# A change to a kernel

A Trainium2 kernel in raw Bass. Each change is traced through the code before it is run; then its result is given, and at the end why.

## The inputs

From the reference program:

~~~python
D_MODEL = 1024
BATCH = 1
SEQ = 256
DEPTH = 1
A_HEADS = 8
A_HEAD_DIM = 64
A_WIDTH = A_HEADS * A_HEAD_DIM
MOBA_BLOCK = 256
MOBA_TOPK = 3
MOBA_QCHUNK = 128
M_HEADS = 4
M_HEAD_DIM = 128
M_WIDTH = M_HEADS * M_HEAD_DIM
M_CONV = 4
M_CHUNK = 64
N_EXPERTS = 32
TOP_K = 4
D_FF = 1024
SWIGLU_LIMIT = 7.0
SWIGLU_ALPHA = 1.702
MOE_BLOCK = 256
ROPE_THETA = 10000.0
EPS = 1e-6
NEG = -1e30
IN_SIZES = (A_WIDTH, A_WIDTH, A_WIDTH, M_WIDTH, M_WIDTH, M_WIDTH, M_WIDTH, M_HEADS, M_HEADS, D_MODEL, D_MODEL)
IN_SPLITS = tuple(sum(IN_SIZES[:i + 1]) for i in range(len(IN_SIZES) - 1))
IN_COLS = sum(IN_SIZES)
kernel_name = 'hybrid_moba_mlstm_moe_block'
_drawn_inputs = setup_inputs
def setup_inputs(seed: int = 0) -> dict:
    key = jax.random.key(seed)
    ks = jax.random.split(key, 18)
    f32 = jnp.float32
    L = DEPTH
    def nrm(k, shape, scale):
        return jax.random.normal(k, shape, f32) * scale
    return {
        'x': nrm(ks[0], (BATCH, SEQ, D_MODEL), 1.0),
        'norm_mix_w': 1.0 + nrm(ks[1], (L, D_MODEL), 0.02),
        'w_in': nrm(ks[2], (L, D_MODEL, IN_COLS), D_MODEL ** -0.5),
        'm_conv_w': nrm(ks[3], (L, M_CONV, 2 * M_WIDTH), M_CONV ** -0.5),
        'm_conv_b': nrm(ks[4], (L, 2 * M_WIDTH), 0.01),
        'm_gate_bias': jnp.concatenate([nrm(ks[5], (L, M_HEADS), 0.1),
                                        3.0 + 3.0 * jax.random.uniform(ks[6], (L, M_HEADS), f32)], axis=-1),
        'm_head_norm_w': 1.0 + nrm(ks[7], (L, M_WIDTH), 0.02),
        'w_branch': nrm(ks[8], (L, A_WIDTH + M_WIDTH, D_MODEL), A_WIDTH ** -0.5),
        'w_out': nrm(ks[9], (L, D_MODEL, D_MODEL), D_MODEL ** -0.5),
        'norm_ffn_w': 1.0 + nrm(ks[10], (L, D_MODEL), 0.02),
        'w_router': nrm(ks[11], (L, D_MODEL, N_EXPERTS), D_MODEL ** -0.5),
        'b_router': nrm(ks[12], (L, N_EXPERTS), 0.01),
        'w_mlp1': nrm(ks[13], (L, N_EXPERTS, D_MODEL, 2 * D_FF), D_MODEL ** -0.5),
        'b_mlp1': nrm(ks[14], (L, N_EXPERTS, 2 * D_FF), 0.01),
        'w_mlp2': nrm(ks[15], (L, N_EXPERTS, D_FF, D_MODEL), D_FF ** -0.5),
        'b_mlp2': nrm(ks[16], (L, N_EXPERTS, D_MODEL), 0.01),
        'norm_final_w': 1.0 + nrm(ks[17], (D_MODEL,), 0.02),
    }
def setup_inputs(seed=0):
    import zlib
    import numpy as np
    out = dict(_drawn_inputs(seed))
    spreads = {}
    factors = {'m_conv_b': 3.531,
     'm_head_norm_w': 2.82,
     'b_mlp1': 8.0,
     'b_mlp2': 8.0,
     'norm_final_w': 2.869}
    for name, (base, spread) in spreads.items():
        noise = np.random.default_rng([zlib.crc32(name.encode()), seed]).standard_normal(out[name].shape)
        drawn = base * np.exp(spread * noise) if base else spread * noise
        out[name] = __import__('jax').numpy.asarray(drawn.astype(out[name].dtype))
    for name, factor in factors.items():
        out[name] = (out[name] * factor).astype(out[name].dtype)
    return out
~~~

## The kernel

This version passes the check below. Parts that the changes do not touch are left out, as marked.

~~~python
from contextlib import ExitStack
import numpy as np
import concourse.bass as bass
from concourse import mybir
F32 = mybir.dt.float32
F32R = mybir.dt.float32r
BF16 = mybir.dt.bfloat16
I32 = mybir.dt.int32
ALU = mybir.AluOpType
ACT = mybir.ActivationFunctionType
AX = mybir.AxisListType.X
P = 128
S = 256
TT = S // P
D = 1024
KB = D // P
AH, ADH = 8, 64
# ... lines 18 to 21 left out
E = 32
TOPK = 4
FF = 1024
C = 64
NR = S // C
# ... lines 27 to 29 left out
PIECES = 3
EPS = 1e-6
NEG = -1e30
N = 512
# ... lines 34 to 38 left out
SLOT = 2 * FF
EARLY = 1
RING = 12
HALF = SLOT // N
# ... lines 43 to 54 left out
ROWS = 4
# ... lines 56 to 60 left out
K_ID, K_LOWER, K_ONES, K_IOTA, K_ROW, K_FOLD = 0, 128, 256, 384, 640, 674
K_COS, K_SIN, K_MASK, K_MASKT, K_SEL, K_END = 706, 834, 898, 1026, 1154, 1666
# ... lines 63 to 103 left out
def build(nc, x, norm_mix_w, w_in, m_conv_w, m_conv_b, m_gate_bias, m_head_norm_w, w_branch, w_out,
          norm_ffn_w, w_router, b_router, w_mlp1, b_mlp1, w_mlp2, b_mlp2, norm_final_w, table, out):
    with ExitStack() as ctx:
# ... lines 107 to 113 left out
        cst = sb("cst", [P, K_END])
# ... lines 115 to 191 left out
        lg = sb("lg", [P, TT, 5, E])
        wfc = sb("wfc", [P, 2, ROWS])
        gate3 = nc.alloc_sbuf_tensor_at("gate_pieces", [P, TT, E + 1, PIECES], BF16, offset=lg_at)
        gate_rest = nc.alloc_sbuf_tensor_at("gate_rest", [P, TT, E + 1], F32, offset=lg_at + 512)
        mx8 = sb("mx8", [P, TT, 16])
        pos = sb("pos", [P, TT, E + 1])
        gate = sb("gate", [P, TT, E + 1])
        cnt = sb("cnt", [1, 5, E])
        first_item = sb("first_item", [1, E + 1], I32)
        item_expert = sb("item_expert", [1, ITEMS + 1], I32)
        item_sum = sb("item_sum", [1, ITEMS + 1])
        b1p = sb("b1p", [PIECES * E, 2 * FF], BF16)
        row_of = sb("row_of", [PIECES * E, C], BF16)
# ... lines 205 to 220 left out
        xgT = moe[:, 0:N].rearrange("p (j g s) -> p j g s", j=4, g=2)
        xg = moe[:, N:2 * N]
# ... lines 223 to 229 left out
        B = [ctx.enter_context(nc.psum_tensor(f"bank{i}", [P, N], F32)) for i in range(8)]
# ... lines 231 to 265 left out
        logits_done, router = sem("logits_done"), sem("router")
        rexp = sem("router_exp")
# ... lines 268 to 272 left out
        row_ready, biased = sem("bias_row_ready"), sem("biased")
        onehot, gath, xg_out, xg_turned, xg_ready = (sem("onehot"), sem("gathered"), sem("xg_out"), sem("xg_turned"),
                                                      sem("xg_ready"))
# ... lines 276 to 281 left out
        rope_step, router_step = sem("rope_step"), sem("router_step")
        count_step = sem("count_step")
# ... lines 284 to 286 left out
        ident = cst[:, K_ID:K_ID + P]
# ... lines 288 to 306 left out
        def _(sp):
            for t in range(TT):
                sp.dma_start(xs[:, t, :], x[0, t * P:(t + 1) * P, :]).then_inc(s_x, 16)
            sp.dma_start(cst[:, K_ID:K_ID + P], table[:, K_ID:K_ID + P]).then_inc(s_ident, 16)
            for u in range(Q_BRANCH):
                if u == 3:
                    sp.dma_start(cst[:, K_ID + P:K_END], table[:, K_ID + P:K_END]).then_inc(s_cst, 16)
                if u == 5:
                    sp.dma_start(wr[:, :, :], w_router[0].rearrange("(k p) n -> p k n", p=P)).then_inc(s_wr, 16)
                    sp.dma_start(brt[:, :], b_router[0:1, :].broadcast_to([P, E])).then_inc(s_wr, 16)
                if u == MIX_RING:
                    sp.dma_start(wfc[:, :, :], norm_ffn_w[0].rearrange("(g q j) -> q g j", g=2, j=ROWS)).then_inc(s_wfc, 16)
# ... lines 319 to 321 left out
                src = w_in2[k0:k0 + HALF * P, c:c + N].rearrange("(k p) n -> p k n", p=P)
                sp.dma_start(raw(u), src).then_inc(landed[slot_of(u)], 16)
# ... lines 324 to 326 left out
            for j in range(4):
                n, br = j // 2, 1 - j % 2
                sp.wait_ge(slots_used, Q_BRANCH + j - MIX_RING + 1)
                src = w_branch2[br * 4 * P:(br + 1) * 4 * P, n * N:(n + 1) * N].rearrange("(k p) n -> p k n", p=P)
                sp.dma_start(raw(Q_BRANCH + j), src).then_inc(landed[slot_of(Q_BRANCH + j)], 16)
            for j in range(4):
                n, half = j // 2, j % 2
# ... lines 334 to 337 left out
                src = w_out2[half * 4 * P:(half + 1) * 4 * P, n * N:(n + 1) * N].rearrange("(k p) n -> p k n", p=P)
                sp.dma_start(raw(Q_OUT + j), src).then_inc(landed[slot_of(Q_OUT + j)], 16)
            def load(e, i, place, pieces=1):
                if i < 4:
                    g, half = i // 2, i % 2
                    src = w_mlp1[0, e, g * N:(g + 1) * N, :].rearrange("(p s) n -> p (s n)", s=ROWS)
                    src = src[:, half * 2 * SLOT:(half + 1) * 2 * SLOT]
                else:
                    src = w_mlp2[0, e].rearrange("(p s) n -> p (s n)", s=2 * ROWS)[:, (i - 4) * 2 * SLOT:(i - 3) * 2 * SLOT]
# ... lines 347 to 352 left out
                elif pieces == 2:
                    at = [0, SLOT, SLOT + FF, 2 * SLOT] if i in half_landed else [0, SLOT, 2 * SLOT]
                    for a, b, done in zip(at, at[1:], (place_landed[place], piece_landed[i], half_landed.get(i))):
                        sp.dma_start(places[place].rearrange("p a n -> p (a n)")[:, a:b], src[:, a:b]).then_inc(done, 16)
                elif place is None:
                    sp.dma_start(once[:, :, :].rearrange("p a n -> p (a n)"), src).then_inc(once_landed, 16)
                else:
                    sp.dma_start(places[place].rearrange("p a n -> p (a n)"), src).then_inc(place_landed[place], 16)
            def wait_freed(after, i):
                sp.wait_ge(slots_used, after * PER_EXPERT + (Q_MOE - PER_EXPERT + 2 * i + 2))
            def load_quad(e, g, place):
                if g < 2:
                    src = w_mlp1[0, e, g * N:(g + 1) * N, :].rearrange("(p s) n -> p (s n)", s=ROWS)
                else:
                    src = w_mlp2[0, e].rearrange("(p s) n -> p (s n)", s=2 * ROWS)
                sp.dma_start(quads[place].rearrange("p a n -> p (a n)"), src).then_inc(place_landed[place], 16)
            sp.wait_ge(p_turned, AH)
            load(0, 0, 0)
            def load_half(e, i, place, k):
                if i < 4:
                    src = w_mlp1[0, e, i // 2 * N:(i // 2 + 1) * N, :].rearrange("(p s) n -> p (s n)", s=ROWS)
                    at = (i % 2 * 2 + k) * SLOT
                else:
                    src, at = w_mlp2[0, e].rearrange("(p s) n -> p (s n)", s=2 * ROWS), ((i - 4) * 2 + k) * SLOT
                sp.dma_start(places[place][:, k, :], src[:, at:at + SLOT]).then_inc(place_landed[place], 16)
# ... lines 378 to 463 left out
        def _(act):
# ... lines 465 to 477 left out
            def take(name, outs, func=ACT.Copy):
                n = SLICES.index(name)
                act.wait_ge(slots_used, 2 * n + 2)
                for j in range(2):
                    src = B[2 * (n % 2) + j][:, :]
                    dst = outs(j)
                    if len(dst.shape) == 3:
                        src = src.rearrange("p (a b) -> p a b", a=dst.shape[1])
                    nc.scalar.activation(dst, src, func).then_inc(taken[name], 1)
            def split(*units):
                for u in units:
# ... lines 489 to 492 left out
                    nc.scalar.activation(hi_flat(u), ring[:, slot_of(u), :], ACT.Copy).then_inc(hi_ready, 1)
# ... lines 494 to 499 left out
            nc.scalar.activation(xn[:, 1, :], xs[:, 1, :], ACT.Copy, scale=st[:, 7:8]).then_inc(xn_ready, 1)
# ... lines 501 to 509 left out
            nc.scalar.activation(wgh, wgate[:, :, :].rearrange("p k (g m) -> p k g m", g=2), ACT.Copy).then_inc(gate_hi, 1)
            split(2, 3)
            act.wait_ge(s_cst, 16)
            nc.scalar.activation(sel2[:, :], cst[0:64, K_SEL:K_SEL + MH * P], ACT.Copy).then_inc(sel_ready, 1)
            split(4)
            act.wait_ge(grow, 4)
            nc.scalar.activation(gr[:, 3, :], gr[:, 2, :], ACT.Exp, scale=-1.0).then_inc(gexp, 1)
# ... lines 517 to 539 left out
            for g in range(2):
                act.dma_start(b2t[g * C:g * C + E, :], b_mlp2[0, :, g * N:(g + 1) * N]).then_inc(b2_in, 16)
# ... lines 542 to 546 left out
            for h in range(MH):
                off = B[4 + h // 2][:, (h % 2) * S + P:(h % 2) * S + 2 * P]
                for b, (src, s0) in enumerate(((dg[:, 2 * h, :], 0), (off, 0), (dg[:, 2 * h + 1, :], 1))):
                    nc.scalar.activation(wm[:, h, b, :], src, ACT.Exp, bias=gcol[:, 0, s0, h:h + 1]).then_inc(wexp, 1)
# ... lines 551 to 562 left out
            def softmax(h):
# ... lines 564 to 566 left out
                for t in range(TT):
                    lo, hi = (0, P) if t == 0 else (P, 3 * P)
                    nc.scalar.activation(ps[:, h % 4, lo:hi], B[4 + h % 4][:, lo:hi], ACT.Exp,
                                         bias=am[:, h, 1, t:t + 1], scale=ADH ** -0.5,
                                         accum_out=am[:, h, 2, t:t + 1]).then_inc(probs, 1)
            def take_pT(h):
# ... lines 573 to 575 left out
                nc.scalar.activation(pt[:, h % 4, :], B[4 + h % 4][:, 0:3 * P], ACT.Copy).then_inc(pT_ready, 1)
# ... lines 577 to 588 left out
            for part in range(PIECES):
                act.dma_start(b1raw[part * E:(part + 1) * E, :], b_mlp1[0]).then_inc(b1_in, 16)
            act.dma_start(wfin[:, :], norm_final_w.rearrange("(a d) -> a d", a=1).broadcast_to([P, D])).then_inc(s_small2, 16)
# ... lines 592 to 601 left out
            def b1_piece(part, ready):
                act.wait_ge(b1_step, ready)
                rows_of = slice(0, (PIECES, 2, 1)[part] * E)
                nc.scalar.activation(b1p[rows_of, :], b1raw[rows_of, :], ACT.Copy).then_inc(b1_ready, 1)
            def merged_hi(t, n):
                act.wait_ge(mg_turned, 2 * n + t + 1)
                nc.scalar.activation(mhi[t][n][:, :, :], B[4 + 2 * t + n][:, :].rearrange("p (k s) -> p k s", k=4),
                                     ACT.Copy).then_inc(mgT_ready, 1)
# ... lines 610 to 613 left out
            def take_xT(t, n):
                act.wait_ge(xT_turned, 4 + 2 * n + t + 1)
                nc.scalar.activation(xnT[:, 4 * n:4 * n + 4, t * P:(t + 1) * P],
                                     B[4 + 2 * t + n][:, :].rearrange("p (k s) -> p k s", k=4), ACT.Copy).then_inc(xT_odd, 1)
            def ffn_root(t):
                act.wait_ge(sumsq, TT + TT + t + 1)
                act.wait_ge(meansq, TT + t + 1)
                nc.scalar.activation(st[:, 4 + t:5 + t], st[:, 9 + 2 * t:10 + 2 * t], ACT.Sqrt, scale=1.0 / D,
                                     bias=st[:, 2 + t:3 + t]).then_inc(root, 1)
# ... lines 623 to 634 left out
            act.wait_ge(b1_ready, PIECES)
            take_xT(0, 0)
            take_xT(1, 0)
            act.wait_ge(sumsq, TT + 2)
            square(0, 1)
            ffn_root(0)
            take_xT(0, 1)
# ... lines 642 to 660 stand in the diff
                nc.scalar.activation(sig, B[4][:, :], ACT.Sigmoid, scale=ALPHA).then_inc(sig_ready, 1)
                take_xg(i + 2)
                act.wait_ge(turned_b, i + 1)
                nc.scalar.activation(actT[:, 2:4, :], B[4][:, 0:2 * P].rearrange("p (j c) -> p j c", j=2), ACT.Copy)\
                  .then_inc(actT_b, 1)
                act.wait_ge(gate_summed, i + 1)
                act.wait_ge(slots_used, i * PER_EXPERT + (Q_MOE + PER_EXPERT))
                nc.scalar.activation(y_hi[:, :], B[7][:, :], ACT.Copy, scale=slot_gate[:, 0:1]).then_inc(yh_ready, 1)
# ... lines 669 to 673 left out
            def final_root(t):
                act.wait_ge(meansq, 2 * TT + t + 1)
                nc.scalar.activation(st[:, 4 + t:5 + t], st[:, 9 + 2 * t:10 + 2 * t], ACT.Sqrt, scale=1.0 / D,
                                     bias=st[:, 2 + t:3 + t]).then_inc(root, 1)
# ... lines 678 to 685 left out
        def _(pe):
            mm = nc.tensor.matmul
            tables = cst[:, K_LOWER:K_LOWER + S]
            def keep_warm(n, table, idle=B[7][:, 0:S]):
                for _ in range(n):
                    mm(idle, table[:, 0:P], table[:, 0:S], start=True, stop=True)
            def turn():
                pe.wait_ge(xn_ready, TT)
                for k in range(KB):
                    for t in range(TT):
                        last = nc.tensor.transpose(B[4 + k // 2][:, (k % 2) * S + t * P:(k % 2) * S + (t + 1) * P],
                                                   xn[:, t, k * P:(k + 1) * P], ident)
                    if k % 2:
                        last.then_inc(xT_turned, 1)
            def turn_x(t, n):
                pe.wait_ge(resid, 2 * n + t + 1)
                for k in range(4 * n, 4 * n + 4):
                    last = nc.tensor.transpose(B[4 + 2 * t + n][:, (k % 4) * P:(k % 4 + 1) * P],
                                               xs[:, t, k * P:(k + 1) * P], ident)
                last.then_inc(xT_turned, 1)
            def project(n, between=None):
                if n >= 2:
                    pe.wait_ge(taken[SLICES[n - 2]], 2)
                for u in (2 * n, 2 * n + 1):
                    w_hi, w_lo = by_k(hi_flat(u)), by_k(lo_flat(u))
                    for part, (w, x) in enumerate(((w_hi, xhi), (w_hi, xlo), (w_lo, xhi))):
# ... lines 712 to 720 left out
                        for j in range(2):
                            bank = B[2 * (n % 2) + j]
                            first, end = part == 0 and u % 2 == 0, part == 2 and u % 2 == 1
                            if n < 2:
                                for f in range(2):
                                    for k in range(HALF):
                                        last = mm(bank[:, f * S:(f + 1) * S],
                                                  w[:, k, (2 * j + f) * P:(2 * j + f + 1) * P],
                                                  x[:, (u % 2) * HALF + k, :], start=(first and f == 0 and k == 0),
                                                  stop=(end and k == HALF - 1), skip_group_check=True)
# ... lines 731 to 744 left out
            nc.tensor.transpose(B[0][:, 0:60], rows[:, :], ident[0:60, 0:60]).then_inc(rows_turned, 1)
# ... lines 746 to 778 left out
            for h in range(MH):
# ... lines 780 to 783 left out
                mm(o[:, S:S + MDH + 1], wm[:, h, 2, :], vaug[:, 1, h, :], start=False, stop=True).then_inc(mpv, 1)
# ... lines 785 to 895 left out
            for c in range(2 * TT):
# ... lines 897 to 900 left out
                halves = (range(0, 4), range(4, KB))
                steps = [(part, half) for half in halves for part in range(3)] if t else [(part, range(KB)) for part in range(3)]
                for part, ks in steps:
# ... lines 904 to 909 left out
                    for k in ks:
# ... lines 911 to 923 left out
                        last = mm(B[(c + 2) % 4][:, :], y[:, k % 4, :], w[:, k % 4, :],
                                  start=(part == 0 and k == 0), stop=(part == 2 and k == KB - 1))
# ... lines 926 to 941 left out
            sel = [lg[:, t, 1, :] for t in range(TT)]
            lower = cst[:, K_LOWER:K_LOWER + P]
            pe.wait_ge(chosen, 1)
            mm(B[6][:, 0:E], lower, sel[0], start=True, stop=True).then_inc(ranked, 1)
            mm(B[7][:, 0:E], ones, sel[0], start=True, stop=False)
            pe.wait_ge(chosen, 2)
            mm(B[7][:, 0:E], lower, sel[1], start=False, stop=True).then_inc(ranked, 1)
            mm(B[4][0:1, 0:E], ones[:, 0:1], sel[0], start=True, stop=False)
            mm(B[4][0:1, 0:E], ones[:, 0:1], sel[1], start=False, stop=True).then_inc(ranked, 1)
            def gather(ready):
                for t in range(TT):
                    pe.wait_ge(onehot, ready - 1 + t)
                    for g in range(2):
                        last = mm(B[6][g * C:(g + 1) * C, :], oneh[:, t, :], xs[:, t, g * N:(g + 1) * N],
                                  start=(t == 0), stop=(t == TT - 1), skip_group_check=True)
                last.then_inc(gath, 1)
            def turn_router_gates(ready):
                pe.wait_ge(gated_ready, ready)
                for t in range(TT):
                    last = nc.tensor.transpose(B[7][:, t * P:(t + 1) * P], gated[:, t, :], ident)
                last.then_inc(gt_turned, 1)
            def turn_gates(ready):
                pe.wait_ge(gated_ready, ready)
                wide = P + TT * PIECES
                for t in range(TT):
# ... lines 967 to 973 stand in the diff
            def scatter_b2():
                for t in range(TT):
                    for g in range(2):
                        for c in range(2):
                            o = c * C
                            mm(B[2 * t + g][o:o + C, :], gatedT[g * C:(g + 1) * C, t * P + o:t * P + o + C],
                               b2t[g * C:(g + 1) * C, :], start=False, stop=False, skip_group_check=True)
            def scatter(y, done=None):
                for t in range(TT):
                    for g in range(2):
                        last = mm(B[2 * t + g][:, :], ohT[g * C:(g + 1) * C, t, :], y[g * C:(g + 1) * C, :],
                                  start=False, stop=False, skip_group_check=True)
                    if done:
                        last.then_inc(done, 1)
# ... lines 988 to 994 stand in the diff
            pe.sem_inc(yh_ready, 1)
            pe.sem_inc(yl_ready, 1)
            pe.wait_ge(b1_ready, PIECES)
            pe.wait_ge(gated_zero, 3)
            landing = landings()
            def chunks(e):
# ... lines 1001 to 1016 left out
                        else:
                            past = [n for p, n in filter(None, landing[:CHUNKS * ((q + 1) * ROUND + c)]) if p == place]
                            assert 0 < need <= past[-1]
                    held.append((places[place_of(CHUNKS * (ROUND + c) + i)], place_landed[place],
                                 r * (16 * step) + 16 * (last - step * len(at))))
                return held
# ... lines 1023 to 1044 stand in the diff
                        pe.wait_ge(opened, 2 * TT)
                        scatter(y_hi)
                        scatter(y_lo)
                    if c == 2:
                        turn_gates(3 * i + 5)
                    pe.wait_ge(held[c][1], held[c][2])
                    mlp1(2 * c, 0)
                    mlp1(2 * c, 1).then_inc(slots_used, 1)
                    if c in in_pieces:
                        pe.wait_ge(*in_pieces[c])
                    mlp1(2 * c + 1, 0)
                    mlp1(2 * c + 1, 1).then_inc(slots_used, 1)
                pe.wait_ge(held[3][1], held[3][2])
                mlp1(KB - 2, 0)
                mlp1(KB - 1, 0).then_inc(glu_done, 1)
                if 3 in in_pieces:
                    pe.wait_ge(*in_pieces[3])
                mlp1(KB - 2, 1)
                if 3 in in_halves:
                    pe.wait_ge(*in_halves[3])
                mlp1(KB - 1, 1).then_inc(slots_used, 2)
                gather(2 * i + 4)
                pe.wait_ge(gT_ready, i + 2)
                for j in range(4):
                    if j % 2 == 0:
                        pe.wait_ge(act_ready, 2 * i + j // 2 + 1)
                    last = nc.tensor.transpose(B[7 if j < 2 else 4][:, (j % 2) * P:(j % 2 + 1) * P],
                                               actv[:, j * P:(j + 1) * P], ident)
# ... lines 1073 to 1075 left out
                turn_rows(i + 2)
                pe.wait_ge(actT_a, i + 1)
                for h in range(2):
                    pe.wait_ge(held[4 + h][1], held[4 + h][2])
                    for j in range(4):
# ... lines 1081 to 1086 left out
                        for g in range(2):
                            last = mm(B[7][g * C:(g + 1) * C, :], actT[:, j, h * C:(h + 1) * C],
                                      held[4 + h][0][:, j // 2, (j % 2) * D + g * N:(j % 2) * D + (g + 1) * N],
                                      start=(j == 0 and h == 0), stop=(j == 3 and h == 1), skip_group_check=True)
# ... lines 1091 to 1093 left out
            last_first = pe.value_load(first_item[0:1, E - 1:E], min_val=1, max_val=ITEMS - 1)
            items = pe.value_load(first_item[0:1, E:E + 1], min_val=1, max_val=ITEMS - 1)
            def experts(r, held):
                after = pe.value_load(first_item[0:1, bass.ds(r * ROUND + 1, 1)], min_val=1, max_val=ITEMS - 1)
                for c in range(1, ROUND + 1):
                    first = after
                    after = pe.value_load(first_item[0:1, bass.ds(r * ROUND + (c + 1), 1)], min_val=1, max_val=ITEMS - 1)
# ... lines 1101 to 1120 left out
        def _(dve):
# ... lines 1122 to 1124 left out
            v.tensor_tensor_reduce(xn[:, 0, :], xs[:, 0, :], xs[:, 0, :], 1.0, 0.0, ALU.mult, ALU.add,
                                   st[:, 0:1]).then_inc(sumsq, 1)
            dve.wait_ge(sumsq, TT)
            v.tensor_scalar(st[:, 2:2 + TT], st[:, 0:TT], 1.0 / D, EPS, ALU.mult, ALU.add).then_inc(meansq, TT)
            dve.wait_ge(root, TT)
            v.reciprocal(st[:, 6:6 + TT], st[:, 4:4 + TT]).then_inc(rstd, TT)
# ... lines 1131 to 1140 left out
            for k in range(4):
                dve.wait_ge(xT_turned, k // 2 + 1)
                src = B[4 + k // 2][:, (k % 2) * S:(k % 2 + 1) * S]
                v.tensor_scalar(xhi[:, k, :], src, wcol(NORM_MIX + k), None, ALU.mult).then_inc(xh_even, 1)
            for half in range(2):
                for k in range(4 * half, 4 * half + 4):
# ... lines 1147 to 1150 left out
                    src = B[4 + k // 2][:, (k % 2) * S:(k % 2 + 1) * S]
                    v.scalar_tensor_tensor(out=xlo[:, k, :], in0=src, scalar=wcol(NORM_MIX + k),
                                           in1=xhi[:, k, :].bitcast(F32), op0=ALU.mult, op1=ALU.subtract).then_inc(xlow, 1)
# ... lines 1154 to 1164 left out
            v.scalar_tensor_tensor(out=gr[:, 0, :], in0=B[4][0:MH, 0:S], scalar=gbias[:, 0:1], in1=gr[:, 3, :],
                                   op0=ALU.add, op1=ALU.add).then_inc(grow, 1)
            v.scalar_tensor_tensor(out=gr[:, 1, :], in0=gr[:, 1, :], scalar=gbias[:, 1:2], in1=gr[:, 2, :],
                                   op0=ALU.add, op1=ALU.add).then_inc(grow, 1)
# ... lines 1169 to 1174 left out
            v.tensor_scalar(gr[:, 3, :], gr[:, 3, :], 1.0, None, ALU.add).then_inc(grow, 1)
            dve.wait_ge(gexp, 2)
            v.scalar_tensor_tensor(out=gr[:, 4, :], in0=gr[:, 1, :], scalar=0.0, in1=gr[:, 3, :],
                                   op0=ALU.min, op1=ALU.subtract).then_inc(grow, 1)
            dve.wait_ge(grow, 6)
            v.tensor_tensor_scan(gr[:, 2, :], gr[:, 4, :], gr[:, 4, :], 0.0, ALU.add, ALU.bypass).then_inc(grow, 1)
            dve.wait_ge(grow, 7)
            v.tensor_tensor(gr[:, 5, :], gr[:, 0, :], gr[:, 2, :], ALU.subtract).then_inc(grow, 1)
            dve.wait_ge(grow, 8)
            v.tensor_tensor_scan(gr[:, 4, :], gr[:, 5, :], gr[:, 5, :], 0.0, ALU.max, ALU.bypass).then_inc(grow, 1)
            dve.wait_ge(grow, 9)
            v.tensor_scalar(m2[0:MH, :], gr[:, 4, :], -1.0, None, ALU.mult).then_inc(grow, 1)
            v.scalar_tensor_tensor(out=gr[:, 7, :], in0=gr[:, 2, :], scalar=-1.0, in1=gr[:, 4, :],
                                   op0=ALU.mult, op1=ALU.subtract).then_inc(grow, 1)
            dve.wait_ge(grow, 10)
            v.scalar_tensor_tensor(out=m2[32:32 + MH, :], in0=gr[:, 4, :], scalar=-1.0, in1=m2[0:MH, :].bitcast(F32),
                                   op0=ALU.mult, op1=ALU.subtract).then_inc(grow, 1)
            lows(4)
            def convolve(g):
                dve.wait_ge(tap, MH * (g + 1))
                for j in range(CONV - 2, -1, -1):
                    for b in range(MH * g, MH * (g + 1)):
# ... lines 1197 to 1199 left out
                        v.scalar_tensor_tensor(out=mqk[:, b, :], in0=pre[:, b, j:j + S], scalar=w,
                                               in1=mqk[:, b, :], op0=ALU.mult, op1=ALU.add).then_inc(conv, 1)
# ... lines 1202 to 1206 left out
            def rotate(g):
# ... lines 1208 to 1210 left out
                for t in range(TT):
                    src = B[2 * (n % 2) + t][:, :].rearrange("p (h d) -> p h d", h=AH)
# ... lines 1213 to 1217 left out
                    v.tensor_tensor(a, src, cos, ALU.mult).then_inc(rope_step, 1)
                    v.tensor_tensor(b[:, :, 32:64], src[:, :, 0:32], sin, ALU.mult).then_inc(rope_step, 1)
                    v.tensor_tensor(b[:, :, 0:32], src[:, :, 32:64], sin, ALU.mult).then_inc(taken[name], 1)
                    dve.wait_ge(rope_step, 4 * (TT * g + t) + 2)
                    dve.wait_ge(taken[name], t + 1)
                    v.tensor_tensor(o[:, :, 0:32], a[:, :, 0:32], b[:, :, 0:32], ALU.subtract).then_inc(rope_step, 1)
                    v.tensor_tensor(o[:, :, 32:64], a[:, :, 32:64], b[:, :, 32:64], ALU.add).then_inc(rope_step, 1)
# ... lines 1225 to 1238 left out
            for b in range(2):
                dst = dg[:, 4 * b:4 * b + 4, :]
                src = B[4 + b][:, :].rearrange("p (a s) -> p a s", a=4)
# ... lines 1242 to 1256 left out
            for h in range(MH):
# ... lines 1258 to 1266 left out
                v.reciprocal(dn[:, h, 1, :], dn[:, h, 0, :]).then_inc(mden, 1)
# ... lines 1268 to 1277 left out
            v.tensor_reduce(hs[:, 0, :, :].rearrange("p t h -> p (t h)"), hsq.rearrange("p (a d) -> p a d", a=8),
                            AX, ALU.add).then_inc(hnorm, 1)
            dve.wait_ge(hnorm, 2)
            v.tensor_scalar(hs[:, 1, :, :], hs[:, 0, :, :], 1.0 / MDH, EPS, ALU.mult, ALU.add).then_inc(hnorm, 1)
            lows(13, 14)
            dve.wait_ge(hroot, 1)
            v.reciprocal(hs[:, 3, :, :], hs[:, 2, :, :]).then_inc(ym, 1)
# ... lines 1285 to 1292 left out
            def head_max(h):
                dve.wait_ge(scored, h + 1)
                o = B[4 + h % 4]
                for t in range(TT):
                    d = o[:, 2 * P * t:2 * P * t + P]
                    v.tensor_tensor(d, d, mask, ALU.add).then_inc(masked, 1)
                dve.wait_ge(masked, 2 * h + 2)
                for t in range(TT):
                    lo, hi = (0, P) if t == 0 else (P, 3 * P)
                    v.tensor_reduce(am[:, h, 0, t:t + 1], o[:, lo:hi], AX, ALU.max).then_inc(smax, 1)
                dve.wait_ge(smax, 2 * h + 2)
                v.tensor_scalar(am[:, h, 1, :], am[:, h, 0, :], -ADH ** -0.5, None, ALU.mult).then_inc(nsmax, 1)
            def head_norm(h):
                dve.wait_ge(probs, 2 * h + 2)
                v.reciprocal(am[:, h, 3, :], am[:, h, 2, :]).then_inc(psum_r, 1)
# ... lines 1308 to 1312 left out
            def take_yaT(j):
                dve.wait_ge(apv, j + 1)
                src = B[4 + 2 * (j % 2)][:, 0:S]
                v.tensor_copy(yhi[:, j, :], src).then_inc(yhi_ready, 1)
                dve.wait_ge(yhi_ready, (0, 0, MH, MH)[j] + j + 1)
                v.tensor_tensor(yalo[:, j, :], src, yhi[:, j, :].bitcast(F32), ALU.subtract).then_inc(yaT_ready, 1)
# ... lines 1319 to 1326 left out
            for b in range(MH):
                dve.wait_ge(ym_turned, MH // 2)
                src = B[4 + b // 2 * 2 + 1][:, (b % 2) * S:(b % 2 + 1) * S]
                v.tensor_scalar(yhi[:, MH + b, :], src, wcol(HEAD_W + b), None, ALU.mult).then_inc(yhi_ready, 1)
                dve.wait_ge(yhi_ready, 2 + b + 1)
                v.scalar_tensor_tensor(out=ylo[1][:, b, :], in0=src, scalar=wcol(HEAD_W + b),
                                       in1=yhi[:, MH + b, :].bitcast(F32), op0=ALU.mult, op1=ALU.subtract)\
# ... lines 1334 to 1339 left out
            v.tensor_tensor(wr[:, :, :], wr[:, :, :], cols[:, NORM_FFN:NORM_FFN + KB].unsqueeze(2).broadcast_to([P, KB, E]),
# ... lines 1341 to 1347 left out
            def take_merged_lo(t, n):
                dve.wait_ge(mgT_ready, 2 * n + t + 1)
                v.tensor_tensor(mlo[t][n][:, :, :], B[4 + 2 * t + n][:, :].rearrange("p (k s) -> p k s", k=4),
                                mhi[t][n][:, :, :].bitcast(F32), ALU.subtract).then_inc(mlo_ready, 1)
            dve.wait_ge(taken["gm1"], 2)
            for c in range(2 * TT):
# ... lines 1354 to 1362 left out
                v.tensor_tensor(mg[:, t, cut], sga[:, t, cut], sgm[:, t, cut], ALU.add).then_inc(merged, 1)
                if c == 0:
                    lows(26, 27)
                if c == 1:
                    dve.wait_ge(b1_in, 16 * PIECES)
                    v.tensor_scalar(b1raw[:, FF:2 * FF], b1raw[:, FF:2 * FF], 1.0, None, ALU.add).then_inc(b1_step, 1)
# ... lines 1369 to 1371 left out
                    take_merged_lo(1, 0)
                    take_merged_lo(0, 1)
            def b1_rest(part):
                dve.wait_ge(b1_ready, part + 1)
                rows_of = slice(0, (2 - part) * E)
                v.tensor_tensor(b1raw[rows_of, :], b1raw[rows_of, :], b1p[rows_of, :], ALU.subtract).then_inc(b1_step, 1)
# ... lines 1378 to 1383 stand in the diff
                v.reciprocal(st[:, 6 + t:7 + t], st[:, 4 + t:5 + t]).then_inc(rstd, 1)
            def take_logits(t):
                dve.wait_ge(logits_done, (1, 3)[t])
                v.tensor_copy(lgT[:, t * P:(t + 1) * P], B[4 + 2 * t][:, 0:P]).then_inc(lgT_ready, 1)
            def scale_logits(t):
                dve.wait_ge(s_wr, 16 * 2)
                dve.wait_ge(rstd, TT + t + 1)
                dve.wait_ge(logits_done, 2 * t + 2)
# ... lines 1392 to 1405 stand in the diff
                cut = slice(n * N, (n + 1) * N)
                if t == 0:
                    dve.wait_ge(mixed, n + 1)
                else:
                    dve.wait_ge(slots_used, Q_OUT + 2 * (n + 1))
                v.tensor_tensor(xs[:, t, cut], B[(c + 2) % 4][:, :], xs[:, t, cut], ALU.add).then_inc(resid, 1)
# ... lines 1412 to 1414 left out
                if c == 1:
                    v.memset(gated, 0.0).then_inc(gated_zero, 1)
                    v.memset(ohT[:, :, :].bitcast(F32), 0.0).then_inc(gated_zero, 1)
                    v.tensor_copy(turner[:, 0:P], ident).then_inc(gated_zero, 1)
                if n == 0:
                    dve.wait_ge(sumsq, TT + c + 1)
                    v.tensor_scalar(st[:, 2 + t:3 + t], st[:, 8 + 2 * t:9 + 2 * t], 1.0 / D, EPS, ALU.mult, ALU.add)\
# ... lines 1422 to 1431 left out
            choose(1)
            def place(e, i):
                first = dve.value_load(first_item[0:1, bass.ds(e, 1)], min_val=0, max_val=ITEMS)
                r = nc.s_assert_within(i - first, 0, NR - 1, skip_runtime_bounds_check_because=
                                       "an expert has 1 to NR tiles, by the sum that made the table")
                return cst[:, bass.ds(r * C + K_IOTA, C)], [pos[:, t, bass.ds(e, 1)] for t in range(TT)]
# ... lines 1438 to 1448 stand in the diff
                v.scalar_tensor_tensor(out=pos[:, t, 0:E], in0=B[6 + t][:, 0:E], scalar=1.0,
                                       in1=lg[:, t, 1, :], op0=ALU.add, op1=ALU.mult).then_inc(pos_ready, 1)
                dve.wait_ge(pos_ready, 2 + t + 1)
# ... lines 1452 to 1479 stand in the diff
            for g in range(2):
                v.tensor_copy(gated[:, :, g * C:g * C + E], gate[:, :, 0:E]).then_inc(gated_ready, 1)
# ... lines 1482 to 1505 stand in the diff
                                    places.unsqueeze(1).broadcast_to([P, 2, C]), at[t], None, ALU.is_equal)\
                     .then_inc(gated_ready, 1)
                v.tensor_copy(turner[:, P:P + TT * PIECES].rearrange("p (t c) -> p t c", c=PIECES),
                              gate3[:, :, e, :].rearrange("p t a c -> p t (a c)")).then_inc(gated_ready, 1)
            own_of(cst[:, K_IOTA:K_IOTA + C], [pos[:, t, 0:1] for t in range(TT)], slice(0, 1))
# ... lines 1511 to 1521 stand in the diff
                after_this = dve.value_load(item_expert[0:1, bass.ds(i + 1, 1)], min_val=0, max_val=E)
                places, at = place(after_this, i + 1)
                one_hots(places, at)
                dve.wait_ge(biased, i + 1)
                bias_row(after_this)
                dve.wait_ge(gt_turned, i + 2)
                wide = P + TT * PIECES
                v.tensor_reduce(slot_gate[:, :], B[7][:, P:P + TT * (wide + PIECES)].rearrange("p (t s) -> p t s", t=TT)[:, :, 0:PIECES],
                                mybir.AxisListType.XY, ALU.add).then_inc(gate_summed, 1)
# ... lines 1531 to 1537 left out
                 .then_inc(act_step, 1)
                dve.wait_ge(slots_used, i * PER_EXPERT + (Q_MOE + KB))
                v.tensor_scalar(B[5][:, :], B[5][:, :], LIMIT + 1.0, 1.0 - LIMIT, ALU.min, ALU.max).then_inc(act_step, 1)
                dve.wait_ge(act_step, 3 * i + 3)
                for j in (0, 2):
                    v.tensor_tensor(actv.rearrange("p (s q) -> p q s", s=ROWS)[:, :, j:j + 2],
                                    B[5][:, :].rearrange("p (q s) -> p q s", s=ROWS)[:, :, j:j + 2],
# ... lines 1545 to 1551 stand in the diff
                                       in1=y_hi[:, :].bitcast(F32), op0=ALU.mult, op1=ALU.subtract).then_inc(yl_ready, 1)
            def final_mean(t):
                dve.wait_ge(sumsq, 3 * TT + 2 * t + 1)
                v.tensor_scalar(st[:, 2 + t:3 + t], st[:, 8 + 2 * t:9 + 2 * t], 1.0 / D, EPS, ALU.mult, ALU.add)\
                 .then_inc(meansq, 1)
            def final_rstd(t):
                dve.wait_ge(root, 2 * TT + t + 1)
                v.reciprocal(st[:, 6 + t:7 + t], st[:, 4 + t:5 + t]).then_inc(rstd, 1)
# ... lines 1560 to 1569 left out
            v.tensor_tensor_reduce(xn[:, 1, N:D], xs[:, 1, N:D], xs[:, 1, N:D], 1.0, 0.0, ALU.mult, ALU.add,
# ... lines 1571 to 1596 left out
~~~

## The check

Each version is built for the chip and then run in the instruction-level simulator with its race detector on. The run must end, and the outputs must be finite and agree with the reference within bounds. A version can fail by a data race, a semaphore race, a deadlock, NaN or inf, wrong values, a read of memory that it has not written, or a refusal by the build. The simulator fills memory that was never written with NaN and refuses most reads of bytes that still belong to an earlier tile.

## Change 1, to the kernel above

~~~diff
--- before.py
+++ after.py
@@ -642,19 +642,23 @@
             square(1, 1)
             ffn_root(1)
             preload(ACT.Exp)
-            act.wait_ge(router_step, 4 * TT + 1)
+            act.wait_ge(router_step, 3 * TT + 2)
             for t in range(TT):
-                nc.scalar.activation(lg[:, t, 2, :], lg[:, t, 0, :], ACT.Exp, bias=mx8[:, t, 8:9]).then_inc(rexp, 1)
+                nc.scalar.activation(lg[:, t, 2, :], lg[:, t, 0, :], ACT.Exp, bias=mx8[:, t, 12:13]).then_inc(rexp, 1)
             def take_xg(ready):
                 act.wait_ge(gath, ready)
                 nc.scalar.activation(xg.rearrange("p (s q) -> p s q", s=ROWS),
                                      B[6][:, :].rearrange("p (q s) -> p s q", s=ROWS), ACT.Copy).then_inc(xg_out, 1)
-            take_xg(1)
+            act.wait_ge(gath, 1)
+            for half in range(2):
+                nc.scalar.activation(xg.rearrange("p (s q) -> p s q", s=ROWS)[:, 2 * half:2 * half + 2],
+                                     B[6][:, :].rearrange("p (q s) -> p s q", s=ROWS)[:, 2 * half:2 * half + 2], ACT.Copy)\
+                  .then_inc(xg_out, 1)
             for t in range(TT):
                 for g in range(2):
                     nc.scalar.activation(B[2 * t + g][:, :], xs[:, t, g * N:(g + 1) * N], ACT.Copy).then_inc(opened, 1)
             act.wait_ge(firsts, 1)
-            act.wait_ge(count_step, 14)
+            act.wait_ge(count_step, 11)
             items = act.value_load(first_item[0:1, E:E + 1], min_val=1, max_val=ITEMS - 1)
             with act.Fori(0, items) as i:
                 act.wait_ge(glu_done, i + 1)
@@ -967,7 +971,7 @@
                     last = mm(B[7][:, t * wide:(t + 1) * wide], own[:, t, :], turner[:, :], start=True, stop=True)
                 last.then_inc(gt_turned, 1)
             def turn_rows(ready):
-                pe.wait_ge(xg_out, ready)
+                pe.wait_ge(xg_out, ready + 1)
                 for j in range(4):
                     last = nc.tensor.transpose(B[6][:, j * P:(j + 1) * P], xg[:, j * P:(j + 1) * P], ident)
                 last.then_inc(xg_turned, 1)
@@ -988,7 +992,11 @@
             gather(2)
             pe.wait_ge(firsts, 1)
             after_first = pe.value_load(first_item[0:1, 1:2], min_val=1, max_val=ITEMS - 1)
-            turn_rows(1)
+            for half in range(2):
+                pe.wait_ge(xg_out, half + 1)
+                for j in range(2):
+                    last = nc.tensor.transpose(B[5 + half][:, j * P:(j + 1) * P], xg[:, (2 * half + j) * P:(2 * half + j + 1) * P], ident)
+                last.then_inc(xg_turned, 1)
             turn_router_gates(2)
             pe.wait_ge(b2_in, 32)
             pe.wait_ge(yw_zero, 3)
@@ -1023,22 +1031,25 @@
             def by_group(columns, g):
                 return columns.rearrange("p (q g s) -> p g q s", g=2, s=ROWS)[:, g]
             def item(i, held, in_pieces={}, in_halves={}):
-                pe.wait_ge(row_ready, i + 1)
-                for u in range(2):
-                    for g in range(2):
-                        last = mm(B[4 + u][g * C:(g + 1) * C, :], row_of[:, :],
-                                  by_group(b1p[:, u * FF:(u + 1) * FF], g), start=True, stop=False,
-                                  skip_group_check=True)
-                last.then_inc(biased, 1)
-                pe.wait_ge(xg_ready, i + 1)
+                def add_bias():
+                    pe.wait_ge(row_ready, i + 1)
+                    for u in range(2):
+                        for g in range(2):
+                            last = mm(B[4 + u][g * C:(g + 1) * C, :], row_of[:, :],
+                                      by_group(b1p[:, u * FF:(u + 1) * FF], g), start=False, stop=False,
+                                      skip_group_check=True)
+                    last.then_inc(biased, 1)
+                pe.wait_ge(xg_ready, 2 * i + 1)
                 def mlp1(k, u):
                     for g in range(2):
                         last = mm(B[4 + u][g * C:(g + 1) * C, :], xgT[:, k % 4, k // 4, :],
                                   by_group(held[k // 2][0][:, k % 2, u * FF:(u + 1) * FF], g),
-                                  start=False, stop=(k == KB - 1), skip_group_check=True)
+                                  start=(k == 0), stop=(k == KB - 1), skip_group_check=True)
                     return last
                 for c in range(3):
                     if c == 1:
+                        pe.wait_ge(xg_ready, 2 * i + 2)
+                        add_bias()
                         pe.wait_ge(gT_ready, i + 1)
                         pe.wait_ge(yh_ready, i + 1)
                         pe.wait_ge(yl_ready, i + 1)
@@ -1378,6 +1389,9 @@
             b1_rest(0)
             take_merged_lo(1, 1)
             v.memset(pos[:, :, E:E + 1], 0.0).then_inc(pos_ready, 1)
+            v.memset(mx8[:, :, 8:8 + TOPK], 3.0e38).then_inc(router_step, 1)
+            v.memset(first_item[:, 0:1], 0).then_inc(count_step, 1)
+            v.tensor_copy(row_of[:, :], cst[0:PIECES * E, K_ROW:K_ROW + 1].broadcast_to([PIECES * E, C])).then_inc(row_ready, 1)
             v.memset(gate[:, :, E:E + 1], 0.0).then_inc(pos_ready, 1)
             def ffn_norm(t):
                 dve.wait_ge(root, TT + t + 1)
@@ -1392,14 +1406,13 @@
                 v.scalar_tensor_tensor(out=lg[:, t, 0, :], in0=B[5][:, t * E:(t + 1) * E], scalar=st[:, 6 + t:7 + t],
                                        in1=brt[:, :], op0=ALU.mult, op1=ALU.add).then_inc(router_step, 1)
             def choose(t):
-                dve.wait_ge(router_step, 4 * t + 1)
+                dve.wait_ge(router_step, 3 * t + 2)
                 v.max(out=mx8[:, t, 0:8], in_=lg[:, t, 0, :]).then_inc(router_step, 1)
-                dve.wait_ge(router_step, 4 * t + 2)
-                v.memset(mx8[:, t, TOPK:8], 3.0e38).then_inc(router_step, 1)
-                dve.wait_ge(router_step, 4 * t + 3)
-                v.match_replace(out=lg[:, t, 3, :], in_to_replace=mx8[:, t, 0:8], in_values=lg[:, t, 0, :],
+                dve.wait_ge(router_step, 3 * t + 3)
+                v.match_replace(out=lg[:, t, 3, :], in_to_replace=mx8[:, t, :].rearrange("p (a b) -> p a b", a=2)[:, :, 0:TOPK],
+                                in_values=lg[:, t, 0, :],
                                 imm_value=-3.0e38).then_inc(router_step, 1)
-                dve.wait_ge(router_step, 4 * t + 4)
+                dve.wait_ge(router_step, 3 * t + 4)
                 v.tensor_tensor(lg[:, t, 1, :], lg[:, t, 0, :], lg[:, t, 3, :], ALU.not_equal).then_inc(chosen, 1)
             for c in range(2 * TT):
                 t, n = c % 2, c // 2
@@ -1438,11 +1451,10 @@
             def one_hots(places, at):
                 for t in range(TT):
                     v.tensor_scalar(oneh[:, t, :], places, at[t], st[:, 6 + t:7 + t], ALU.is_equal, ALU.mult).then_inc(onehot, 1)
-            def take_xgT(ready):
-                dve.wait_ge(xg_turned, ready)
-                v.tensor_tensor(xgT, B[6][:, :].rearrange("p (j g s) -> p j g s", j=4, g=2),
-                                wfc[:, :, :].rearrange("p g j -> p j g").unsqueeze(3).broadcast_to([P, ROWS, 2, C]), ALU.mult)\
-                 .then_inc(xg_ready, 1)
+            def take_xgT(half, src):
+                v.tensor_tensor(xgT[:, 2 * half:2 * half + 2], src.rearrange("p (j g s) -> p j g s", j=2, g=2),
+                                wfc[:, :, 2 * half:2 * half + 2].rearrange("p g j -> p j g").unsqueeze(3)
+                                .broadcast_to([P, 2, 2, C]), ALU.mult).then_inc(xg_ready, 1)
             for t in range(TT):
                 dve.wait_ge(chosen, t + 1)
                 dve.wait_ge(ranked, t + 1)
@@ -1452,28 +1464,26 @@
                 v.tensor_scalar(oneh[:, t, :], cst[:, K_IOTA:K_IOTA + C], pos[:, t, 0:1], st[:, 6 + t:7 + t],
                                 ALU.is_equal, ALU.mult).then_inc(onehot, 1)
             dve.sem_inc(gT_ready, 1)
-            v.tensor_scalar(mx8[:, :, 8:9], mx8[:, :, 0:1], -1.0, None, ALU.mult).then_inc(router_step, 1)
+            v.tensor_scalar(mx8[:, :, 12:13], mx8[:, :, 0:1], -1.0, None, ALU.mult).then_inc(router_step, 1)
             dve.wait_ge(ranked, TT + 1)
-            v.tensor_scalar(cnt[:, 0, :], B[4][0:1, 0:E], C + 0.5, 1.0, ALU.is_gt, ALU.add).then_inc(count_step, 1)
-            v.tensor_scalar(cnt[:, 1, :], B[4][0:1, 0:E], 2 * C + 0.5, None, ALU.is_gt).then_inc(count_step, 1)
-            v.tensor_scalar(cnt[:, 2, :], B[4][0:1, 0:E], 3 * C + 0.5, None, ALU.is_gt).then_inc(count_step, 1)
-            v.memset(first_item[:, 0:1], 0).then_inc(count_step, 1)
+            v.tensor_tensor(cnt[:, 0:NR - 1, :], B[4][0:1, 0:E].unsqueeze(1).broadcast_to([1, NR - 1, E]),
+                            cst[0:1, K_IOTA + C - 1:K_IOTA + (NR - 1) * C:C].unsqueeze(2).broadcast_to([1, NR - 1, E]),
+                            ALU.is_gt).then_inc(count_step, 1)
+            dve.wait_ge(count_step, 2)
+            v.tensor_reduce(cnt[:, 4, :], cnt[:, 0:NR - 1, :].rearrange("p j e -> p e j"), AX, ALU.add).then_inc(count_step, 1)
+            dve.wait_ge(count_step, 3)
+            v.tensor_tensor_scan(cnt[:, 3, :], cnt[:, 4, :], cst[0:1, K_ONES:K_ONES + E], 0.0, ALU.add, ALU.add)\
+             .then_inc(count_step, 1)
             dve.wait_ge(count_step, 4)
-            v.tensor_tensor(cnt[:, 0, :], cnt[:, 0, :], cnt[:, 1, :], ALU.add).then_inc(count_step, 1)
-            dve.wait_ge(count_step, 5)
-            v.tensor_tensor(cnt[:, 0, :], cnt[:, 0, :], cnt[:, 2, :], ALU.add).then_inc(count_step, 1)
-            dve.wait_ge(count_step, 6)
-            v.tensor_tensor_scan(cnt[:, 3, :], cnt[:, 0, :], cnt[:, 0, :], 0.0, ALU.add, ALU.bypass).then_inc(count_step, 1)
-            dve.wait_ge(count_step, 7)
             v.tensor_copy(first_item[:, 1:E + 1], cnt[:, 3, :]).then_inc(firsts, 1)
             dve.wait_ge(rexp, 2)
             v.tensor_tensor(lg[:, :, 4, :], lg[:, :, 2, :], lg[:, :, 1, :], ALU.mult).then_inc(router, 1)
             dve.wait_ge(router, 1)
-            v.tensor_reduce(mx8[:, :, 9:10].rearrange("p t a -> p (t a)"), lg[:, :, 4, :], AX, ALU.add).then_inc(router, 1)
+            v.tensor_reduce(mx8[:, :, 13:14].rearrange("p t a -> p (t a)"), lg[:, :, 4, :], AX, ALU.add).then_inc(router, 1)
             dve.wait_ge(router, 2)
-            v.reciprocal(mx8[:, :, 10:11], mx8[:, :, 9:10]).then_inc(router, 1)
+            v.reciprocal(mx8[:, :, 14:15], mx8[:, :, 13:14]).then_inc(router, 1)
             dve.wait_ge(router, 3)
-            v.tensor_tensor(gate[:, :, 0:E], lg[:, :, 4, :], mx8[:, :, 10:11].broadcast_to([P, TT, E]), ALU.mult)\
+            v.tensor_tensor(gate[:, :, 0:E], lg[:, :, 4, :], mx8[:, :, 14:15].broadcast_to([P, TT, E]), ALU.mult)\
              .then_inc(router, 1)
             dve.wait_ge(router, 4)
             dve.wait_ge(gated_zero, 2)
@@ -1482,24 +1492,25 @@
             def bias_row(e):
                 v.tensor_copy(row_of[:, :], cst[0:PIECES * E, bass.ds(e + K_ROW, 1)].broadcast_to([PIECES * E, C]))\
                  .then_inc(row_ready, 1)
-            v.tensor_copy(row_of[:, :], cst[0:PIECES * E, K_ROW:K_ROW + 1].broadcast_to([PIECES * E, C])).then_inc(row_ready, 1)
             spread = moe[0:1, N:N + ITEMS * E].rearrange("p (i e) -> p i e", e=E)
             dve.wait_ge(s_wfc, 16)
-            take_xgT(1)
+            for half in range(2):
+                dve.wait_ge(xg_turned, half + 1)
+                take_xgT(half, B[5 + half][:, 0:2 * P])
             dve.wait_ge(gt_turned, 1)
             v.tensor_copy(gatedT, B[7][:, 0:S]).then_inc(lgT_ready, 1)
             dve.wait_ge(mg_turned, 2 * TT)
             dve.wait_ge(firsts, 1)
             v.tensor_copy(gate3[:, :, :, 0], gate[:, :, :]).then_inc(count_step, 1)
+            dve.wait_ge(count_step, 5)
+            v.tensor_tensor(gate_rest[:, :, :], gate[:, :, :], gate3[:, :, :, 0], ALU.subtract).then_inc(count_step, 1)
+            dve.wait_ge(count_step, 6)
+            v.tensor_copy(gate3[:, :, :, 1], gate_rest[:, :, :]).then_inc(count_step, 1)
+            dve.wait_ge(count_step, 7)
+            v.tensor_tensor(gate_rest[:, :, :], gate_rest[:, :, :], gate3[:, :, :, 1], ALU.subtract).then_inc(count_step, 1)
             dve.wait_ge(count_step, 8)
-            v.tensor_tensor(gate_rest[:, :, :], gate[:, :, :], gate3[:, :, :, 0], ALU.subtract).then_inc(count_step, 1)
+            v.tensor_copy(gate3[:, :, :, 2], gate_rest[:, :, :]).then_inc(count_step, 1)
             dve.wait_ge(count_step, 9)
-            v.tensor_copy(gate3[:, :, :, 1], gate_rest[:, :, :]).then_inc(count_step, 1)
-            dve.wait_ge(count_step, 10)
-            v.tensor_tensor(gate_rest[:, :, :], gate_rest[:, :, :], gate3[:, :, :, 1], ALU.subtract).then_inc(count_step, 1)
-            dve.wait_ge(count_step, 11)
-            v.tensor_copy(gate3[:, :, :, 2], gate_rest[:, :, :]).then_inc(count_step, 1)
-            dve.wait_ge(count_step, 12)
             def own_of(places, at, e):
                 for t in range(TT):
                     v.tensor_scalar(own[:, t, :].rearrange("p (g s) -> p g s", g=2),
@@ -1511,11 +1522,11 @@
             v.tensor_tensor(spread, cnt[:, 3, :].unsqueeze(1).broadcast_to([1, ITEMS, E]),
                             cst[0:1, K_IOTA:K_IOTA + ITEMS].unsqueeze(2).broadcast_to([1, ITEMS, E]), ALU.is_lt)\
              .then_inc(count_step, 1)
-            dve.wait_ge(count_step, 13)
+            dve.wait_ge(count_step, 10)
             v.tensor_reduce(item_sum[:, 0:ITEMS], spread, AX, ALU.add).then_inc(count_step, 1)
-            dve.wait_ge(count_step, 14)
+            dve.wait_ge(count_step, 11)
             v.tensor_copy(item_expert[:, 0:ITEMS], item_sum[:, 0:ITEMS]).then_inc(count_step, 1)
-            dve.wait_ge(count_step, 15)
+            dve.wait_ge(count_step, 12)
             items = dve.value_load(first_item[0:1, E:E + 1], min_val=1, max_val=ITEMS - 1)
             with dve.Fori(0, items) as i:
                 dve.wait_ge(gath, i + 1)
@@ -1545,7 +1556,9 @@
                                     lin.rearrange("p (q s) -> p q s", s=ROWS)[:, :, j:j + 2], ALU.mult).then_inc(act_ready, 1)
                 dve.wait_ge(turned_a, i + 1)
                 v.tensor_copy(actT[:, 0:2, :], B[7][:, 0:2 * P].rearrange("p (j c) -> p j c", j=2)).then_inc(actT_a, 1)
-                take_xgT(i + 2)
+                dve.wait_ge(xg_turned, i + 3)
+                for half in range(2):
+                    take_xgT(half, B[6][:, half * 2 * P:(half + 1) * 2 * P])
                 dve.wait_ge(gate_summed, i + 1)
                 dve.wait_ge(yh_ready, i + 2)
                 v.scalar_tensor_tensor(out=y_lo[:, :], in0=B[7][:, :], scalar=slot_gate[:, 0:1],
~~~

### Trace

1. The hunks, in order.
 - ACT: the `router_step` wait becomes `3 * TT + 2`; the Exp bias moves to `mx8[:, t, 12:13]`; the first xg copy is split in two, each with an `xg_out` increment; the `count_step` wait goes 14 to 11.
 - PE: `turn_rows` waits `ready + 1`; the first turning goes half into `B[5]`, half into `B[6]`; bias matmuls move to c == 1 with `start=False`, and `mlp1` starts at k == 0; `xg_ready` is counted by two.
 - DVE: three early writes (`mx8[:, :, 8:12]`, `first_item[:, 0:1]`, `row_of`); `choose` loses its memset; `take_xgT` works by halves; the tile count uses a broadcast compare, a reduce and a scan; `mx8` scratch moves to 12..14; the `count_step` numbers shift.

2. `router_step`. The early memset makes 1. Each t adds `scale_logits`, `max` and `match_replace`. With scale and choose of one t together, as the old `4 * t + 1` required:
 - t=0: scale 2, wait 2, max 3, wait 3, replace 4, wait 4.
 - t=1: scale 5, wait 5, max 6, wait 6, replace 7, wait 7.
 The negated maximum makes 8, and ACT waits 3*2+2 = 8. All increments come from DVE, whose queue is strict FIFO, and every dependent step has a wait.

3. Does the replacement still take the top four only? `mx8[:, t, :]` has 16 words; viewed as 2 by 8 and cut `0:TOPK`, it names words 0..3 and 8..11, eight in all. Words 8..11 hold 3.0e38 from the memset, which match no logit. `max` writes 0..7 and so never destroys them. Scratch at 12, 13 and 14 lies outside both ranges. The operand is a `[P, 2, 4]` pattern where `[P, 8]` stood. It has eight elements per partition and fp32 SBUF alignment; the Trainium skill does not say that a match operand must be one-dimensional. This is a residual risk on the build side.

4. `count_step`: memset 1, compare 2, reduce 3, scan 4, then gate pieces 5, 6, 7, 8, 9, `spread` 10, `item_sum` 11, `item_expert` 12. The printed waits are 2, 3, 4, 5, 6, 7, 8, 9, 10, 11, 12, each equal to the producer just before its reader. ACT's 11 means that `spread` has been read by the reduce, as the old 14 did. `firsts` follows the wait for 4, so it also covers the early zero in `first_item`.

5. Is the tile count the same? The slice begins at 384+63 = 447, stops at 384+192 = 576, step 64: columns 447, 511 and 575, three, matching `NR - 1`. If iota began at 0 the values would be 63, 127, 191 and a count of exactly 64 would get two tiles. But `pos` is `(B + 1) * sel`, zero where unselected, and compared with iota by `is_equal`; zero must not match. `spread` also needs `end < i + 1` to mean `end <= i`. Iota is therefore 1-based, and the limits are 64, 128 and 192, equivalent to C+0.5 and so on for whole counts. The scan adds `cnt[:, 4]` and a one from `K_ONES` to the state each step, restoring the 1 formerly added in the first compare. `cnt` has five rows, so row 4 exists. Only one input of the compare is PSUM, which VectorE allows.

6. First xg. ACT writes columns 0..255 of xg (s = 0, 1) and makes `xg_out` 1; PE then transposes j = 0, 1 from those columns into `B[5]`. Does this collide with ACT still reading `B[6]`? The banks differ. The second half waits `xg_out` 2, after ACT's last read of `B[6]`, and writes `B[6][:, 0:256]`. Was `B[5]` free? Its logits are read in `scale_logits`; both reads precede `chosen`, `pos`, `onehot`, `gather` and `xg_out` through waits.

7. DVE reads `B[5][:, 0:256]` at `xg_turned` 1 into `xgT[:, 0:2]`, then `B[6]` at 2 into `xgT[:, 2:4]`. `wfc[:, :, 2h:2h+2]` viewed as j, g and broadcast to `[P, 2, 2, C]` matches 256 columns. `spread` overwrites part of xg only after the wait for 2, when all transposes have read it.

8. Loop counts. At i=0 `take_xg(2)` makes `xg_out` 3; `turn_rows(2)` waits 3 and makes `xg_turned` 3; DVE waits i+3 = 3, then makes `xg_ready` 4. Item 1 waits 3 and 4. At i=5 the figures are 8, 8 and `xg_ready` 14; item 6 waits 13 and 14. The last trip follows the same formula and its surplus has no printed waiter.

9. Does c=0 use only the first half? k=0, 1 give `k % 4` = 0, 1: half 0. k=2, 3 come after the wait `2 * i + 2`. k=4, 5 return to half 0 with g=1. The rewrite of `xgT` for the next item waits on `turn_rows`, issued behind all of this item's mlp1; PE matmuls complete in order.

10. PSUM flags. `mlp1(0, u)` with start covers partitions 0-63 for g=0 and 64-127 for g=1, whole quadrants and all 512 columns of `B[4 + u]`. The clears are disjoint. The bias then finds every bit set and adds. `B[4]` and `B[5]` both see k=0 before `add_bias`, and the bias lands before `glu_done`.

11. Removed guard: item 0 formerly waited `row_ready` before touching `B[4]` and `B[5]`. Now `xg_ready` 1 precedes. DVE's `B[5]` read completes at that increment, and the `B[4]` count read lies behind `firsts`, which PE awaited. For later items, `act_ready` covers the `B[5]` read, and `xg_ready` 2i+1 follows; the wait on `actT_b` falls in left-out lines, not altered.

12. Could the later bias hang the loop? DVE waits `biased` i+1 before its `gt_turned` wait. PE reaches `add_bias` needing weights, both `xg_ready` counts and `row_ready` i+1, all issued before that DVE wait: the first `row_of` gives 1, and each `bias_row` gives i+2 afterwards. `gT_ready`, `yh_ready` and `turn_gates` come after `add_bias`. No cycle appears.

13. Early `row_of` reads `cst` column 640; the rope and mask work on DVE already uses the same DMA's part of `cst`, its wait being in left-out lines. `mx8`, `first_item` and `row_of` are separate `sb` allocations in the printed code.

14. No fault is found. The riskiest new access is `mlp1(0, 1)` overwriting `B[5]` at item 0, closed by `pe.wait_ge(xg_ready, 2 * i + 1)`; the split match operand remains the main build uncertainty. The forecast is a pass.

Verdict before the run: it passes the check (chance of passing: 84 in 100).

### Result

The version passed the check.

## Why change 1 passed

A near version failed with a data race:

~~~text
PsumBankConflict: PSUM bank conflict (core 0): PE WRITE(bank6) and the earlier Activation READ(bank6) both use PSUM bank 6, partitions 0-31, and nothing orders them: the earlier instruction is Activation instruction #147 and engine PE is only synchronized with Activation instructions through #146.
Prior Instruction I-1053 : ACT Activation out=[dt.float32@xn_set+768:[[2048, 128], [1, 256]]] in=[dt.float32@bank6_set+2:[[512, 128], [1, 2], [4, 128]], 0, 1, 0] func=ActivationFunctionType.Copy  update:S[xg_out]++1
[cut]
~~~

From that version to this one:

~~~diff
--- before.py
+++ after.py
@@ -996,5 +996,5 @@
                 pe.wait_ge(xg_out, half + 1)
                 for j in range(2):
-                    last = nc.tensor.transpose(B[6 - half][:, j * P:(j + 1) * P], xg[:, (2 * half + j) * P:(2 * half + j + 1) * P], ident)
+                    last = nc.tensor.transpose(B[5 + half][:, j * P:(j + 1) * P], xg[:, (2 * half + j) * P:(2 * half + j + 1) * P], ident)
                 last.then_inc(xg_turned, 1)
             turn_router_gates(2)
@@ -1049,4 +1049,5 @@
                 for c in range(3):
                     if c == 1:
+                        pe.wait_ge(xg_ready, 2 * i + 2)
                         add_bias()
                         pe.wait_ge(gT_ready, i + 1)
@@ -1060,6 +1061,4 @@
                     pe.wait_ge(held[c][1], held[c][2])
                     mlp1(2 * c, 0)
-                    if c == 0:
-                        pe.wait_ge(xg_ready, 2 * i + 2)
                     mlp1(2 * c, 1).then_inc(slots_used, 1)
                     if c in in_pieces:
@@ -1498,5 +1497,5 @@
             for half in range(2):
                 dve.wait_ge(xg_turned, half + 1)
-                take_xgT(half, B[6 - half][:, 0:2 * P])
+                take_xgT(half, B[5 + half][:, 0:2 * P])
             dve.wait_ge(gt_turned, 1)
             v.tensor_copy(gatedT, B[7][:, 0:S]).then_inc(lgT_ready, 1)
~~~

The delicate place is the first turning of `xg`. ACT now copies it in two instructions, and both read `B[6]`. After `xg_out` reaches 1, only the first read is known to have finished. In this version the half turned at that point goes to `B[5 + half]` = `B[5]`. `B[6]` is written only when `pe.wait_ge(xg_out, half + 1)` asks for 2, after the second copy.

The near version had `B[6 - half]`, so PE wrote bank 6 after a wait for 1. The message names this pair: ACT instruction #147 reading bank 6 from offset 2 into `xn_set+768`, with PE synchronized only through #146. By the printed views that is the second half-copy. In the kernel before the change a single copy did all the reading, so its wait for 1 sufficed.

The PSUM page gives the deciding rule: engines must be ordered per bank and 32-partition quadrant, whatever the columns. The message agrees.

The bank swap also makes `B[5]` hold half 0. Its read therefore ends by `xg_ready` `2 * i + 1`, before `mlp1(0, 1)` overwrites `B[5]`, and the wait for `2 * i + 2` can stand at c == 1.

The trace in hindsight. Step 6 decided it: different banks for the first half, and a wait for 2 before `B[6]` is written. Step 14 put the greatest risk at `mlp1(0, 1)` over `B[5]`; the near version failed instead at the place step 6 had closed.

The pass settles step 3's doubt whether the build takes the two-by-four match operand. It also bears out step 5's 1-based iota, inferred because the table is not printed. Left-out lines carried step 2 (the order of scaling and choosing), step 11 (the `actT_b` wait) and step 13 (the wait for `cst`). The simulator pass leaves the match operand's behaviour on the chip open.

To carry over. When one PSUM read is split so that another engine can start after the first part, check which bank that engine writes: until the last part has been read, the source bank and quadrant are still in use, even at other columns.
